# A change to a kernel

A Trainium2 kernel in raw Bass. Each change is traced through the code before it is run; then its result is given, and at the end why.

## The inputs

From the reference program:

~~~python
D_MODEL = 1024
BATCH = 1
SEQ = 256
DEPTH = 2
RMS_EPS = 1e-6
CONV_WIDTH = 4
N_BRANCH = 3
LRU_WIDTH = 1024
LRU_BLOCKS = 16
LRU_BLOCK_DIM = LRU_WIDTH // LRU_BLOCKS
LRU_C = 8.0
GDN_HEADS = 8
GDN_DK = 128
GDN_DV = 128
GDN_QK_WIDTH = GDN_HEADS * GDN_DK
GDN_V_WIDTH = GDN_HEADS * GDN_DV
GDN_CHUNK = 64
RWKV_HEADS = 16
RWKV_HD = 64
RWKV_WIDTH = RWKV_HEADS * RWKV_HD
RWKV_DECAY_RANK = 64
RWKV_ICLR_RANK = 64
RWKV_GATE_RANK = 128
RWKV_GN_EPS = 64e-5
RWKV_SIZES = (RWKV_WIDTH, RWKV_WIDTH, RWKV_WIDTH, RWKV_DECAY_RANK, RWKV_ICLR_RANK, RWKV_GATE_RANK)
RWKV_IN_WIDTH = sum(RWKV_SIZES)
RWKV_OFFSETS = tuple(sum(RWKV_SIZES[:i + 1]) for i in range(len(RWKV_SIZES) - 1))
IN_SIZES = (LRU_WIDTH, LRU_WIDTH, 2 * GDN_QK_WIDTH + GDN_V_WIDTH, GDN_V_WIDTH, GDN_HEADS, GDN_HEADS, RWKV_IN_WIDTH, N_BRANCH * D_MODEL)
IN_WIDTH = sum(IN_SIZES)
IN_OFFSETS = tuple(sum(IN_SIZES[:i + 1]) for i in range(len(IN_SIZES) - 1))
PEER_HEADS = 8
PEER_NKEYS = 128
~~~

The reference program's inputs, by name, type and shape:

~~~text
x: float32 [1, 256, 1024]
norm_mix_w: float32 [2, 1024]
norm_ffn_w: float32 [2, 1024]
final_norm_w: float32 [1024]
w_in: float32 [2, 1024, 12560]
lru_conv_w: float32 [2, 4, 1024]
lru_conv_b: float32 [2, 1024]
lru_w_a: float32 [2, 16, 64, 64]
lru_b_a: float32 [2, 1024]
lru_w_x: float32 [2, 16, 64, 64]
lru_b_x: float32 [2, 1024]
lru_lambda: float32 [2, 1024]
gdn_conv_w: float32 [2, 4, 3072]
gdn_a_log: float32 [2, 8]
gdn_dt_bias: float32 [2, 8]
gdn_norm_w: float32 [2, 128]
rwkv_mu: float32 [2, 3328]
rwkv_w0: float32 [2, 1024]
rwkv_w_up: float32 [2, 64, 1024]
rwkv_a0: float32 [2, 1024]
rwkv_a_up: float32 [2, 64, 1024]
rwkv_g_up: float32 [2, 128, 1024]
rwkv_k_k: float32 [2, 1024]
rwkv_k_a: float32 [2, 1024]
rwkv_r_k: float32 [2, 16, 64]
rwkv_lnx_w: float32 [2, 1024]
rwkv_lnx_b: float32 [2, 1024]
merge_b: float32 [2, 3072]
p_lru: float32 [2, 1024, 1024]
p_gdn: float32 [2, 1024, 1024]
p_rwkv: float32 [2, 1024, 1024]
w_out: float32 [2, 1024, 1024]
peer_wq: float32 [2, 1024, 2048]
peer_keys: float32 [2, 8, 2, 128, 128]
peer_u: float32 [2, 16384, 1024]
peer_v: float32 [2, 16384, 1024]
~~~

## The kernel

This version passes the check below. Parts that the changes do not touch are left out, as marked.

~~~python
import math
from collections import namedtuple
from contextlib import ExitStack
import concourse.bass as bass
from concourse import mybir
F32 = mybir.dt.float32
U32 = mybir.dt.uint32
F32R = mybir.dt.float32r
ALU = mybir.AluOpType
ACT = mybir.ActivationFunctionType
AX = mybir.AxisListType
P = 128
T = 256
D = 1024
KT = D // P
NB = T // P
# ... lines 17 to 38 left out
        self.sem, self.book, self.name, self.looped, self.n = sem, book, name, looped, 0
# ... lines 40 to 45 left out
    def one(self, label=None):
        self.n += 1
        if label:
            self.book[self.name, label] = self.n
        return 1
# ... lines 51 to 55 left out
    def at(self, label, i=0):
        return (i + 1) * self.per() + self.index(label) if self.looped else self.index(label)
    def before(self, label, i):
        return i * self.per() + self.index(label)
    def now(self, i=0):
        assert self.n > 0
        return (i + 1) * self.per() + self.n if self.looped else self.n
# ... lines 63 to 66 left out
def _program(nc, ctx, A, out, book):
# ... lines 68 to 84 left out
        at = sum(n for other, n in CONST_COLS[:[x for x, _ in CONST_COLS].index(name)])
        v = made_of_shapes[:, at:at + dict(CONST_COLS)[name]]
        return v.rearrange("p (x c) -> p x c", c=P) if kw.get("rows") else v
    ident = const("ident")
    ones = const("ones")
    blk64 = const("blk64")
    upto = const("upto")
    after = const("after")
# ... lines 93 to 105 left out
    banks = [ctx.enter_context(nc.psum_tensor(f"bank{i}", [P, 512], F32)) for i in range(8)]
# ... lines 107 to 129 left out
    ya, yb, yc = base(KT, T), base(KT, T), base(KT, T)
# ... lines 131 to 133 left out
    class MixNorm:
# ... lines 135 to 176 left out
        def scalar(self, a, w, between=lambda n: None):
            V, S, hw, rs = self.V, self.S, self.hw, self.rs
            def weighted(ks):
                for k in ks:
                    a.activation(hw[:, k], h[:, k], ACT.Copy, scale=w[:, k:k + 1]).then_inc(S.sem, S.one(f"hw{k}"))
# ... lines 182 to 184 left out
            a.activation(rs, rs, ACT.Sqrt).then_inc(S.sem, S.one("root"))
            weighted(range(self.FIRST, KT))
            between(1)
        def vector(self, v, between=lambda: None):
            V, E, S, rs = self.V, self.E, self.S, self.rs
            self.square(v, 3).then_inc(V.sem, V.one("sq3"))
            v.wait_ge(E.sem, E.at("ss"))
            v.tensor_scalar(rs, self.ss, 1.0 / D, EPS, ALU.mult, ALU.add).then_inc(V.sem, V.one("ms"))
            between()
            v.wait_ge(S.sem, S.at("root"))
            v.reciprocal(rs, rs).then_inc(V.sem, V.one("rs"))
# ... lines 196 to 222 left out
    def turn(te, ps, n):
        for _ in range(n):
            te.matmul(ps[:, 0:P], ident, ident, start=True, stop=True)
    def project(te, ps, slot, x=None, ks=range(KT)):
        x = xn if x is None else x
        for k in ks:
            mm = te.matmul(ps, ring[:, slot, k * P:(k + 1) * P], x[:, k, :], start=(k == 0), stop=(k == KT - 1))
        return mm
    class Split:
# ... lines 232 to 240 left out
        def rest(self, v, raw, n, parity, halves=(0, 1)):
            for half in halves:
                v.wait_ge(self.high, 2 * n + half + 1)
                v.tensor_tensor(f32r(w_parts[:, 1, parity, self.cols(half)]), raw[:, self.cols(half)],
                                w_parts[:, 0, parity, self.cols(half)], ALU.subtract).then_inc(self.low, 1)
        def free(self, sp, n):
            sp.wait_ge(self.low, 2 * n + 2)
        def project(self, te, ps, n, parity, part, x_parts=x_parts):
            for k in range(2 * part, 2 * part + 2):
                self.project_k(te, ps, n, parity, k, x_parts)
        def project_k(self, te, ps, n, parity, k, x_parts=x_parts):
# ... lines 252 to 261 left out
            engine.wait_ge(self.used, self.PRIME + 2 * n + 2)
        def skip(self, engine, sem, n, tiles, prime=0):
            engine.wait_ge(sem, prime + 2 * n)
            engine.sem_inc(sem, 2 * tiles)
    def softplus_exp(a, S, x, e, tag):
# ... lines 267 to 273 stand in the diff
        v.wait_ge(V.sem, V.now())
        v.tensor_tensor(z, z, e, ALU.mult).then_inc(V.sem, V.one())
        v.wait_ge(V.sem, V.now())
# ... lines 277 to 290 stand in the diff
            self.pload = lru_params
            self.par, self.wax = gdn_made.lru_par, gdn_made.lru_gates
            self.small = gdn_made.lru_small
            r = Region(LRU_GATES_AT)
            self.rr, self.ii = r(KT, T), r(KT, T)
# ... lines 296 to 298 left out
            self.c = {n: k for k, n in enumerate(LRU_COLS)}
# ... lines 300 to 314 left out
                k, x = divmod(m, 2)
                bias = self.c[("ba", "bx")[x]]
                a.wait_ge(self.E.sem, self.E.at(self.name(m)))
                a.activation((self.rr, self.ii)[x][:, k, :], banks[self.BANKS[m]][:, 0:T], ACT.Sigmoid, bias=self.par[:, k, bias:bias + 1])\
                    .then_inc(self.S.sem, self.S.one(self.name(m)))
# ... lines 320 to 331 stand in the diff
            for k in ks:
                v.wait_ge(S.sem, S.at(f"r{k}"))
                v.tensor_scalar(rr[:, k, :], rr[:, k, :], spl[:, k:k + 1], LRU_C, ALU.mult, ALU.mult).then_inc(V.sem, V.one(f"nla{k}"))
        def scalar(self, a, tile, decays, rates):
            V, S, rr, aa, bb = self.V, self.S, self.rr, self.aa, self.bb
            a.wait_ge(V.sem, V.at(f"nla{KT - 1}"))
            a.activation(bb, rr, ACT.Tanh).then_inc(S.sem, S.one("tanh"))
            a.activation(aa, rr, ACT.Exp, scale=-1.0).then_inc(S.sem, S.one("a"))
# ... lines 340 to 342 left out
            a.activation(rr, rr, ACT.Exp, scale=-2.0).then_inc(S.sem, S.one("a2"))
# ... lines 344 to 347 left out
            a.activation(ya, ya, ACT.Gelu_apprx_tanh).then_inc(S.sem, S.one("gelu"))
# ... lines 349 to 352 left out
        def vector(self, v, tile, decays):
# ... lines 354 to 363 left out
            for n in range(2):
                ks = slice(n * KT // 2, (n + 1) * KT // 2)
                v.tensor_tensor(bb[:, ks], bb[:, ks], ii[:, ks], ALU.mult).then_inc(V.sem, V.one("bx"))
# ... lines 367 to 375 left out
            v.tensor_tensor(ya, ya, rr, ALU.mult).then_inc(V.sem, V.one("ya"))
# ... lines 377 to 381 left out
    def invert64_pe(te, E, S, V, G, i, NLM, T_, TT, X, bX, bY, bYT, fill, whole=False, apart=False, inside=None):
# ... lines 383 to 416 left out
    def invert64_vec(v, E, V, i, T_, TT, bY, bYT, fill, whole=None):
# ... lines 418 to 445 left out
    lru = Lru()
# ... lines 447 to 475 left out
    def rwkv_phase(l):
# ... lines 477 to 479 left out
        V, S, E, G = steps("rwB_vec", True), steps("rwB_act", True), steps("rwB_pe", True), steps("rwB_pool", True)
        VF, SF, EF = steps("rwF_vec", True), steps("rwF_act", True), steps("rwF_pe", True)
# ... lines 482 to 499 left out
        small = r_(2 * P)
        lmu, lom = r_(2), r_(2)
        Z = r_(3, T)
        assert r_.at_ == LRU_GATES_AT
        WA, SG = r_(T), r_(T)
        (kkr, sq, sg, cs, cm, Pm, Pp, Pi, rs, aa, kk, kf, kp, nb) = (r_(T) for _ in range(14))
# ... lines 506 to 523 left out
        b2, b3, b4, b5, b6, b7 = banks[2:8]
# ... lines 525 to 537 left out
        def sync(sp):
# ... lines 539 to 541 left out
            sp.dma_start(small, A["rwkv_up"][l, 0]).then_inc(loaded[3], 16)
# ... lines 543 to 561 left out
            def other_tiles(i, ahead):
                sp.wait_ge(E.sem, E.before("gate", i))
                sp.dma_start(small, A["rwkv_up"][l, i]).then_inc(loaded[3], 16)
# ... lines 565 to 591 left out
        def pe_piece(te, i, j, first=False):
# ... lines 593 to 601 left out
        def pe_gates(te, i):
            te.wait_ge(loaded[3], 16 * i + 16)
            te.matmul(b5[:, 0:T], small[0:64, 0:P], WA[0:64, :], start=True, stop=True).then_inc(EA.sem, EA.one("w"))
            te.matmul(b6[:, 0:T], small[64:128, 0:P], WA[64:128, :], start=True, stop=True).then_inc(EA.sem, EA.one("a"))
        def pe_sums(te, i):
            te.wait_ge(SA.sem, SA.at(step_of("a", i), i))
            te.wait_ge(VA.sem, VA.at(step_of("sq", i), i))
            te.matmul(b6[:, 0:T], blk64, sq, start=True, stop=True).then_inc(EA.sem, EA.one("ss"))
        def act_gates(a, i):
            a.wait_ge(VA.sem, VA.before("KR", i))
            a.wait_ge(EA.sem, EA.at("a", i))
            a.activation(sg, b5[:, 0:T], ACT.Sigmoid, bias=col(i, "w0")).then_inc(SA.sem, SA.one("sg"))
            a.activation(aa, b6[:, 0:T], ACT.Sigmoid, bias=col(i, "a0")).then_inc(SA.sem, SA.one("a"))
        def act_decays(a, i):
            a.wait_ge(VA.sem, VA.at(step_of("cm", i), i))
            a.activation(Pp, cs, ACT.Exp, scale=-DECAY).then_inc(SA.sem, SA.one("Pp"))
            a.activation(Pm, cm, ACT.Exp, scale=-DECAY).then_inc(SA.sem, SA.one("Pm"))
            a.activation(Pi, cs, ACT.Exp, scale=DECAY).then_inc(SA.sem, SA.one("Pi"))
        def act_roots(a, i):
            a.wait_ge(VA.sem, VA.at(step_of("rs0", i), i))
            a.activation(rs, rs, ACT.Sqrt).then_inc(SA.sem, SA.one("rs"))
        def vec_decays(v, i):
# ... lines 624 to 626 left out
            v.tensor_tensor(cm, cs, sg, ALU.subtract).then_inc(VA.sem, VA.one("cm"))
# ... lines 628 to 630 left out
        def vec_squares(v, i):
            v.wait_ge(VA.sem, VA.at("shift1", i))
            v.tensor_scalar(kkr, Z[:, 1], col(i, "k_k"), None, ALU.mult).then_inc(VA.sem, VA.one())
            v.tensor_tensor(kp, Z[:, 1], kf, ALU.mult).then_inc(VA.sem, VA.one("kp"))
            v.wait_ge(VA.sem, VA.now(i))
            v.tensor_tensor(sq, kkr, kkr, ALU.mult).then_inc(VA.sem, VA.one("sq"))
        def vec_sums(v, i):
            v.wait_ge(EA.sem, EA.at("ss", i))
            v.tensor_scalar(rs, b6[:, 0:T], EPS, None, ALU.add).then_inc(VA.sem, VA.one("rs0"))
        def vec_bonus(v, i):
            v.scalar_tensor_tensor(rk, Z[:, 0], col(i, "r_k"), kp, ALU.mult, ALU.mult).then_inc(VA.sem, VA.one("rk"))
        def vec_roots(v, i, half):
            at = slice(half * P, half * P + P)
            v.wait_ge(SA.sem, SA.at(step_of("rs", i), i))
            v.reciprocal(rs[:, at], rs[:, at]).then_inc(VA.sem, VA.one())
        def vec_key(v, i):
            v.wait_ge(VA.sem, VA.now(i))
            v.tensor_tensor(kk, kkr, rs, ALU.mult).then_inc(VA.sem, VA.one())
# ... lines 649 to 658 left out
        def vec_queries(v, i):
            two = lambda x: x.rearrange("p (b c) -> p b c", b=NB)
            v.tensor_tensor(KR[:, :, 1], two(Z[:, 0]), two(Pp), ALU.mult).then_inc(VA.sem, VA.one())
# ... lines 662 to 666 left out
        def pe_side(te, i, what, ks, more):
            ps = f_bank[int(what[1])]
            for k in ks:
                if k == 0:
                    if what == "f1":
                        te.wait_ge(SF.sem, SF.before("f3", i))
                    elif what == "f0":
                        te.wait_ge(*((VA.sem, VA.at("shift1", i + 1)) if more else lru.gate_done(9)))
                    elif what == "f2":
                        te.wait_ge(*((VA.sem, VA.at("shift2", i + 1)) if more else lru.gate_done(12)))
                    else:
                        te.wait_ge(SF.sem, SF.at({"f3": "f0", "f4": "f2"}[what], i))
                n = SIDES.index(what)
                if n < 2:
                    if k % (KT // 2) == 0:
                        te.wait_ge(side_rest, 4 * i + 2 * n + k // (KT // 2) + 1)
                    w_hi, w_lo = f32r(side_high[:, n, k * P:(k + 1) * P]), f32r(side_low[:, n, k * P:(k + 1) * P])
                    x_hi, x_lo = (f32r(x_parts[:, x, k]) for x in range(2))
                    te.matmul(ps, w_hi, x_hi, start=(k == 0), stop=False)
                    te.matmul(ps, w_hi, x_lo, start=False, stop=False)
                    mm = te.matmul(ps, w_lo, x_hi, start=False, stop=(k == KT - 1))
                    if k == KT - 1:
                        mm.then_inc(EF.sem, EF.one(what))
                else:
                    W.project_k(te, ps, tile(what, i), parity(what, i), k)
# ... lines 692 to 712 left out
        def pool_side_rest(g, i, n):
            for half in range(2):
                g.wait_ge(side_rounded, 4 * i + 2 * n + half + 1)
                g.tensor_tensor(f32r(side_low[:, n, W.cols(half)]), ring[:, F_SLOT + n, W.cols(half)],
                                side_high[:, n, W.cols(half)], ALU.subtract).then_inc(side_rest, 1)
        def act_side(a, i, n):
# ... lines 719 to 722 left out
            if n == 0:
                a.activation(ya[:, i], f_bank[n], ACT.Copy).then_inc(SF.sem, SF.one("f0"))
            elif n == 1:
                a.activation(yb[:, i], f_bank[n], ACT.Identity, bias=lru_par[:, i, lc["cb"]:lc["cb"] + 1],
                             scale=lru_par[:, i, lc["w3"]:lc["w3"] + 1]).then_inc(SF.sem, SF.one("f1"))
# ... lines 728 to 737 left out
        def act_piece(a, i, s):
            if s == 2:
                a.wait_ge(V.sem, V.before("bv", i))
                a.wait_ge(E.sem, E.before("vT", i))
# ... lines 742 to 744 left out
            a.activation(Z[:, s, :], ps_of(s, i), ACT.Copy, scale=col(i, "om_" + "rkv"[s])).then_inc(SA.sem, SA.one(f"z{s}"))
# ... lines 746 to 749 left out
        def pe_body(te, i, more):
            def fill(lev, y):
                if more:
                    pe_piece(te, i + 1, 2 * lev + y)
                elif lev and y == 0:
                    if lev == 1:
                        te.wait_ge(SF.sem, SF.before("f4", i))
                        te.wait_ge(VF.sem, VF.at("tap3", i))
                        te.wait_ge(lru.pload, 32)
# ... lines 759 to 774 left out
            mm.then_inc(E.sem, E.one("vT"))
            te.matmul(b6[:, T:2 * T], small[:, P:2 * P], SG, start=True, stop=True).then_inc(E.sem, E.one("gate"))
# ... lines 777 to 810 left out
            def first_fill(lev, y):
                if (lev, y) == (1, 0):
                    te.matmul(b7[:, 0:T], blk64, rk, start=True, stop=True).then_inc(E.sem, E.one("bonus"))
# ... lines 814 to 835 left out
            for q in range(T // CH):
                b, hf = divmod(q, 2)
                if q:
# ... lines 839 to 843 left out
                    if q == 1 and not more:
                        te.wait_ge(*lru.gate_done(10))
                    te.matmul(b5[:, 0:P], KR[:, b, 0], St, start=True, stop=True).then_inc(E.sem, E.one(f"R{q}"))
# ... lines 847 to 917 left out
        def act_body(a, i, more):
# ... lines 919 to 951 left out
            a.activation(BK, b5[:, :].rearrange("p (m c) -> p m c", m=4), ACT.Copy).then_inc(S.sem, S.one("BK"))
            a.wait_ge(E.sem, E.at("vT", i))
# ... lines 954 to 958 left out
            a.activation(gt, b6[:, T:2 * T], ACT.Copy).then_inc(S.sem, S.one("gate"))
# ... lines 960 to 963 left out
            a.activation(T_, b5[:, 0:4 * CH].rearrange("p (m c) -> p m c", m=4), ACT.Copy).then_inc(S.sem, S.one("invT"))
            a.wait_ge(E.sem, E.at("AV", i))
            a.activation(AVO, b6[:, :].rearrange("p (m c) -> p m c", m=4), ACT.Copy).then_inc(S.sem, S.one("AVO"))
            invert64_act(a, E, S, i, X, b2, fill)
            for q in range(T // CH):
                a.wait_ge(E.sem, E.at(f"U{q}", i))
                rows = halves[q % 2]
                a.activation(UX[rows, q % 2], b7[rows, 0:P], ACT.Copy).then_inc(S.sem, S.one(f"U{q}"))
# ... lines 972 to 993 left out
        def scalar(a):
            norm.scalar(a, norm_w[:, 2 * l], lambda n: act_round(a, 0, "k", halves=(n,)))
            a.activation(norm.root, ones[:, 0:1], ACT.Tanh).then_inc(S0.sem, S0.one("table"))
            def high(half):
                ks = slice(half * KT // 2, (half + 1) * KT // 2)
                norm.half_ready(a, half)
                a.activation(f32r(x_parts[:, 0, ks]), xn[:, ks], ACT.Copy).then_inc(x_high, 1)
            def lora(s):
                a.wait_ge(V0.sem, V0.at(f"z{s}"))
                a.activation((WA, SG)[s], (rk, kf)[s], ACT.Copy, scale=lom[:, s:s + 1]).then_inc(S0.sem, S0.one(f"l{s}"))
# ... lines 1004 to 1030 left out
        def vec_body(v, i, more):
            def fill(n):
                if more and n == 2:
                    vec_decays(v, i + 1)
                if n == 2:
                    if more:
                        vec_piece(v, i + 1, 0)
# ... lines 1038 to 1043 stand in the diff
                    vec_piece(v, i + 1, 1)
# ... lines 1045 to 1050 stand in the diff
                    vec_rest(v, i, "f0", (1,))
            if more:
                VA.begin()
            VF.begin()
            V.begin()
            for x, (dst, bk) in enumerate(((G1, (b2, b4)), (G2, (b3, b7)))):
                v.wait_ge(E.sem, E.at(f"g{x}", i))
                for hh in range(2):
                    v.tensor_tensor(dst[:, 2 * hh:2 * hh + 2].rearrange("p b x c -> p b (x c)"),
                                    bk[hh][:, 0:NB * P].rearrange("p (b c) -> p b c", b=NB),
                                    rmask64.rearrange("p x c -> p (x c)").unsqueeze(1).to_broadcast([P, NB, P]),
                                    ALU.mult).then_inc(V.sem, V.one(f"m{x}{hh}"))
                if x == 0:
                    v.wait_ge(V.sem, V.now(i))
                    v.tensor_tensor(TT, G1[:, :, 0], lmask64[:, 0].unsqueeze(1).to_broadcast([P, 4, CH]), ALU.mult)\
                        .then_inc(V.sem, V.one())
                    v.wait_ge(V.sem, V.now(i))
                    v.tensor_tensor(TT, TT, ident64.unsqueeze(1).to_broadcast([P, 4, CH]), ALU.add)\
# ... lines 1069 to 1073 left out
            v.tensor_tensor(bv, b7[:, 0:T], Z[:, 2], ALU.mult).then_inc(V.sem, V.one("bv"))
            if more:
                vec_rest(v, i + 1, "k")
            v.wait_ge(S.sem, S.at("invT", i))
            invert64_vec(v, E, V, i, T_, TT, b3, b4, fill)
            def out_add(q):
                b, hf = divmod(q, 2)
                rows = halves[hf]
# ... lines 1082 to 1089 stand in the diff
                if q:
                    v.wait_ge(E.sem, E.at(f"R{q}", i))
                    v.tensor_tensor(Rs[rows], b5[rows, 0:P], AVO[rows, b], ALU.add).then_inc(V.sem, V.one(f"R{q}"))
                    if not more:
                        lru.vector_logs(v, range(3 * q - 3, min(3 * q, KT)))
# ... lines 1095 to 1107 left out
            bc = lambda x: x.unsqueeze(2).to_broadcast([P, 4, HD])
# ... lines 1109 to 1124 left out
            v.reciprocal(va4, va4).then_inc(V.sem, V.one())
# ... lines 1126 to 1132 left out
            v.tensor_scalar(y, b4[:, 0:T], col(i, "ln_w"), col(i, "ln_b"), ALU.mult, ALU.add).then_inc(V.sem, V.one("y0"))
# ... lines 1134 to 1136 left out
            v.tensor_tensor(yc[:, i], y, gt, ALU.mult).then_inc(V.sem, V.one("y2"))
# ... lines 1138 to 1144 left out
        def vector(v):
            norm.vector(v, lambda: vec_rest(v, 0, "k", (0,)))
            def whole(s):
                v.wait_ge(E0.sem, E0.at(f"lora{s}"))
                v.tensor_tensor((rk, kf)[s], banks[2 + s][:, 0:T], norm.rs, ALU.mult).then_inc(V0.sem, V0.one(f"z{s}"))
# ... lines 1150 to 1154 left out
            def low(half):
                ks = slice(half * KT // 2, (half + 1) * KT // 2)
                norm.half_ready(v, half)
                v.wait_ge(x_high, half + 1)
                v.tensor_tensor(f32r(x_parts[:, 1, ks]), xn[:, ks], x_parts[:, 0, ks], ALU.subtract).then_inc(x_low, 1)
# ... lines 1160 to 1176 left out
            v.tensor_scalar(kkr, Z[:, 1], col(0, "k_k"), None, ALU.mult).then_inc(VA.sem, VA.one())
# ... lines 1178 to 1186 left out
            v.tensor_tensor(kp, Z[:, 1], kf, ALU.mult).then_inc(VA.sem, VA.one())
# ... lines 1188 to 1227 left out
    def gdn_phase(l, rwkv):
# ... lines 1229 to 1231 left out
        V, S, E, G = steps("gdB_vec", True), steps("gdB_act", True), steps("gdB_pe", True), steps("gdB_pool", True)
        VG, EG = steps("gdG_vec", True), steps("gdG_pe", True)
# ... lines 1234 to 1241 left out
        st = r_(4, 4)
        GZ = r_(2, T)
        rs = r_(8)
# ... lines 1245 to 1247 left out
        GB = r_(2, 4, P)
        RB = r_(8, P)
        KQ = r_(4, 2, P)
        KN, DT = r_(4, P), r_(4, P)
        assert r_.at_ == lru.gates_end
        Z = r_(8, T)
        assert r_.at_ == LRU_DECAYS_AT
        DTs, DTi, eg, nkbe, qe = (r_(4, P) for _ in range(5))
        NLT, QKT, Kt, Vt = r_(4, P), r_(4, P), r_(4, P), r_(4, P)
# ... lines 1257 to 1265 left out
        b2, b3, b4, b5, b6, b7 = banks[2:8]
        four = lambda b: b[:, :].rearrange("p (m c) -> p m c", m=4)
        qs = Z[:, 0:2].rearrange("p h (b c) -> p (h b) c", b=NB)
        ks = Z[:, 2:4].rearrange("p h (b c) -> p (h b) c", b=NB)
        bc4 = lambda x: x.unsqueeze(1).to_broadcast([P, 4, P])
        def sync(sp):
# ... lines 1272 to 1274 left out
            for i in range(1, NI):
# ... lines 1276 to 1281 left out
                if i > 1:
                    sp.wait_ge(EG.sem, EG.before("g3", i - 1))
                    tile_g(sp, l, i - 1, 3)
                for n in range(3):
                    sp.wait_ge(EG.sem, EG.before(f"g{n}", i))
# ... lines 1287 to 1290 left out
            sp.wait_ge(EG.sem, EG.before("g3", NI - 1))
# ... lines 1292 to 1295 left out
            for n in range(4):
                sp.wait_ge(EG.sem, EG.at(f"g{n}", NI - 1))
# ... lines 1298 to 1301 left out
        ps_g = [banks[n % 2][:, 0:T] for n in range(4)]
        def pe_piece(te, i, s, parts=range(4), first=False):
            for part in parts:
# ... lines 1305 to 1313 left out
                if first:
                    mm = project(te, ps_of(s, i), s % 4, ks=range(2 * part, 2 * part + 2))
                    if part == 3:
                        mm.then_inc(EA.sem, EA.one(f"z{s}"))
                else:
                    W.project(te, ps_a[s], 8 * i + s, s % 2, part)
        def act_round(a, i, s):
            a.wait_ge(loaded[s % 4], 32 * i + 16 * (s // 4) + 16)
# ... lines 1322 to 1328 stand in the diff
            elif n == 1:
                te.wait_ge(VG.sem, VG.before("g3", i))
            elif n == 2:
                te.wait_ge(VG.sem, VG.at("g0", i))
            elif more:
# ... lines 1334 to 1340 stand in the diff
            v.tensor_tensor(z, z, ps_g[n], ALU.mult).then_inc(VG.sem, VG.one(f"g{n}"))
        def act_piece(a, i, s, first=False):
            if s == 0:
                a.wait_ge(V.sem, V.before("kb", i))
                a.wait_ge(E.sem, E.before("vT", i))
# ... lines 1346 to 1349 left out
            if s < 6:
                w3 = par[:, 2 * i + s % 2, 4 * (s // 2) + 3:4 * (s // 2) + 4]
                a.activation(Z[:, s, :], ps_of(s, i), ACT.Copy, scale=w3).then_inc(SA.sem, SA.one(f"z{s}"))
            else:
                a.activation(Z[:, s, :], ps_of(s, i), ACT.Copy).then_inc(SA.sem, SA.one(f"z{s}"))
        def vec_piece(v, i, s):
# ... lines 1356 to 1358 left out
            for sh in (1, 2, 3):
# ... lines 1360 to 1362 left out
                v.scalar_tensor_tensor(Z[:, s, sh:T], ps_of(s, i)[:, 0:T - sh], par[:, 2 * i + s % 2, tap:tap + 1],
                                       Z[:, s, sh:T], ALU.mult, ALU.add).then_inc(VA.sem, VA.one(f"tap{sh}_{s}"))
        def pe_body(te, i, more):
            def fill(n, y):
# ... lines 1367 to 1369 left out
                    pe_piece(te, i + 1, n, (range(3), range(3, 4))[y])
                elif n and (y == 0 or n > 5):
                    if (n, y) == (1, 0):
                        te.wait_ge(VG.sem, VG.at("g1", i))
                    turn(te, ps_g[1], 2)
# ... lines 1375 to 1400 stand in the diff
            mm.then_inc(E.sem, E.one("kT"))
            te.wait_ge(V.sem, V.at("kb", i))
            for q in range(4):
                bk = (b2, b3)[q // 2]
                mm = te.matmul(bk[:, (q % 2) * T:(q % 2 + 1) * T], KN[:, q], KQ[:, q], start=True, stop=True)
                if q % 2:
                    mm.then_inc(E.sem, E.one(f"g{q // 2}"))
            pe_side(te, i, 2, more)
            te.wait_ge(S.sem, S.at("eg", i))
            te.wait_ge(V.sem, V.at("TT0", i))
            te.sem_inc(passed, 1)
            for q in range(4):
                for rows in halves:
                    mm = te.matmul(b4[rows, q * CH:(q + 1) * CH], TT[rows, q], ident64[rows], start=True, stop=True)
# ... lines 1415 to 1421 left out
            invert64_pe(te, E, S, V, G, i, NLM, T_, TT, X, b5, b2, b3, level_fill, whole=True, apart=True)
            te.wait_ge(V.sem, V.at("inv5T", i))
            te.sem_inc(passed, 1)
            for q in range(4):
                mm = te.matmul(b5[64:128, q * CH:(q + 1) * CH], NLT[0:64, q, 64:128], T_[0:64, q], start=True, stop=True)
# ... lines 1427 to 1436 left out
            te.wait_ge(S.sem, S.at("Vt", i))
            two = lambda b: b[:, 0:2 * P].rearrange("p (h c) -> p h c", h=2)
            for hh in range(2):
                mm = te.matmul(two(b6)[:, hh], TW[:, 2 * hh], Vt[:, 2 * hh], start=True, stop=True)
# ... lines 1441 to 1443 left out
            for hh in range(2):
                mm = te.matmul(two(b4)[:, hh], Kt[:, 2 * hh], Us[:, hh], start=True, stop=True)
            mm.then_inc(E.sem, E.one("S"))
            for hh in range(2):
                mm = te.matmul(two(b7)[:, hh], QKT[:, 2 * hh], Us[:, hh], start=True, stop=True)
            mm.then_inc(E.sem, E.one("O0"))
            te.wait_ge(S.sem, S.at("S", i))
            for hh in range(2):
                mm = te.matmul(two(b5)[:, hh], nkbe[:, 2 * hh + 1], St[:, hh], start=True, stop=True)
            mm.then_inc(E.sem, E.one("R"))
            fill(7, 1)
            te.wait_ge(V.sem, V.at("R", i))
            for hh in range(2):
                mm = te.matmul(two(b6)[:, hh], TW[:, 2 * hh + 1], Rs[:, hh], start=True, stop=True)
# ... lines 1458 to 1464 left out
            pe_side(te, i, 3, more)
            te.wait_ge(V.sem, V.at("on", i))
            for hh in range(2):
                for b in range(NB):
                    mm = te.transpose(four(b3)[:, 2 * hh + b], O[:, b, hh], ident)
            mm.then_inc(E.sem, E.one("yT"))
            if not more:
                turn(te, b4, 5)
            E.end()
            EG.end()
        def tensor(te):
            te.wait_ge(pload, 64)
            E.prime(te)
            EG.prime(te)
# ... lines 1479 to 1486 left out
            te.wait_ge(*lru.gate_done(2 * KT - 1))
            for s in range(8):
                if s == 3:
                    te.wait_ge(V0.sem, V0.at("g"))
                    te.matmul(b3[:, 0:16], upto, GA[:, 0], start=True, stop=True)
# ... lines 1492 to 1494 left out
            te.wait_ge(lru.V.sem, lru.V.at("ya"))
# ... lines 1496 to 1499 left out
        def act_body(a, i, more):
# ... lines 1501 to 1503 left out
                if more:
                    act_piece(a, i + 1, n)
            if more:
                SA.begin()
# ... lines 1508 to 1526 stand in the diff
            a.wait_ge(E.sem, E.at("T0", i))
            a.activation(T_, b4[:, 0:4 * CH].rearrange("p (m c) -> p m c", m=4), ACT.Copy).then_inc(S.sem, S.one("invT"))
            fill(0)
            invert64_act(a, E, S, i, X, b5, fill)
            a.wait_ge(E.sem, E.at("inv6X", i))
            a.activation(X[64:128], b5[64:128, 0:4 * CH].rearrange("p (m c) -> p m c", m=4), ACT.Copy).then_inc(S.sem, S.one("inv6X"))
# ... lines 1533 to 1535 left out
            a.activation(Us, two(b6), ACT.Copy).then_inc(S.sem, S.one("U0"))
            a.wait_ge(E.sem, E.at("S", i))
            a.activation(St, two(b4), ACT.Copy).then_inc(S.sem, S.one("S"))
            a.wait_ge(E.sem, E.at("O0", i))
            a.activation(O[:, 0], two(b7), ACT.Copy).then_inc(S.sem, S.one("O0"))
            a.wait_ge(E.sem, E.at("U1", i))
            a.activation(Us, two(b6), ACT.Copy).then_inc(S.sem, S.one("U1"))
# ... lines 1543 to 1550 left out
        def scalar(a):
            def decays():
                a.activation(ea, rows[:, 0], ACT.Exp).then_inc(S0.sem, S0.one("ea"))
# ... lines 1554 to 1557 left out
            def rates():
# ... lines 1559 to 1563 left out
                a.activation(GA[:, 3], b3[:, 16:32], ACT.Exp).then_inc(S0.sem, S0.one("erev"))
# ... lines 1565 to 1570 left out
            lru.scalar(a, lambda s: act_piece(a, 0, s, first=True), decays, rates)
# ... lines 1572 to 1575 left out
        def vec_body(v, i, more):
# ... lines 1577 to 1579 left out
                if more:
                    vec_piece(v, i + 1, n)
            if more:
                VA.begin()
            VG.begin()
# ... lines 1585 to 1592 stand in the diff
                vec_rest(v, i + 1, 0)
            v.wait_ge(E.sem, E.at("ss", i))
# ... lines 1595 to 1607 stand in the diff
            v.scalar_tensor_tensor(KQ[:, :, 1], qs, GDN_SCALE, four(b3), ALU.mult, ALU.mult).then_inc(V.sem, V.one())
# ... lines 1609 to 1614 stand in the diff
            v.tensor_tensor(DTi, DT, bc4(gmask[:, 1]), ALU.mult).then_inc(V.sem, V.one())
            v.wait_ge(V.sem, V.now(i))
            for x, bk in enumerate((b2, b3)):
                ps = bk[:, :].rearrange("p (m x c) -> p m x c", m=2, x=2)
                v.wait_ge(E.sem, E.at(f"g{x}", i))
# ... lines 1620 to 1622 left out
            for rows in halves:
                v.tensor_tensor(TT[rows], NLT[rows, :, rows], lmask64[rows, 0].unsqueeze(1).to_broadcast([CH, 4, CH]), ALU.mult)\
                    .then_inc(V.sem, V.one())
            v.wait_ge(V.sem, V.now(i))
            v.tensor_tensor(TT, TT, ident64.unsqueeze(1).to_broadcast([P, 4, CH]), ALU.add).then_inc(V.sem, V.one("TT0"))
# ... lines 1628 to 1630 left out
            for x, bk in enumerate((b2, b3)):
                ps = bk[:, :].rearrange("p (m x c) -> p m x c", m=2, x=2)
                v.tensor_tensor(QKT[:, 2 * x:2 * x + 2], ps[:, :, 1], DTi[:, 2 * x:2 * x + 2], ALU.mult)\
                    .then_inc(V.sem, V.one("QKT"))
            v.wait_ge(S.sem, S.at("eg", i))
            v.scalar_tensor_tensor(nkbe, KQ[:, :, 0], -1.0, eg, ALU.mult, ALU.mult).then_inc(V.sem, V.one())
            v.tensor_tensor(qe, KQ[:, :, 1], eg, ALU.mult).then_inc(V.sem, V.one("qe"))
# ... lines 1638 to 1644 left out
            v.wait_ge(E.sem, E.at("R", i))
            v.wait_ge(S.sem, S.at("Vt", i))
            v.tensor_tensor(Rs, two(b5), Vt.rearrange("p (h b) c -> p h b c", h=2)[:, :, 1], ALU.add).then_inc(V.sem, V.one("R"))
            fill(7)
            v.wait_ge(S.sem, S.at("O1", i))
            v.tensor_tensor(eg, O4, O4, ALU.mult).then_inc(V.sem, V.one())
            v.wait_ge(V.sem, V.now(i))
            v.tensor_reduce(va4, eg, AX.X, ALU.add).then_inc(V.sem, V.one())
# ... lines 1653 to 1655 left out
            v.reciprocal(va4, va4).then_inc(V.sem, V.one())
            v.wait_ge(V.sem, V.now(i))
            v.tensor_tensor(O4, O4, va4.unsqueeze(2).to_broadcast([P, 4, P]), ALU.mult).then_inc(V.sem, V.one("on"))
# ... lines 1659 to 1666 left out
        def vector(v):
            def decays():
# ... lines 1669 to 1672 left out
                softplus_log(v, V0, al, e0, z0, z1, m0, e0)
# ... lines 1674 to 1726 left out
    def ffn_weighted(a, S, l, k):
        a.activation(ffn_hw[:, k], h[:, k], ACT.Copy, scale=norm_w[:, 2 * l + 1, k:k + 1]).then_inc(S.sem, S.one(f"hw{k}"))
    merge_rows, merge_act, merge_split = steps("wo_vec"), steps("mg_act"), Split("mg")
    PLAIN, MERGE_TILES = 2, 2 * KT - 2
    def merge_phase(l):
        V, V2, S = steps("mg_vec"), merge_rows, merge_act
        E, V0 = steps("mg_pe"), steps("mg0_vec")
# ... lines 1734 to 1754 left out
        def tensor(te):
            te.sem_inc(W.used, W.PRIME)
            for s in range(PLAIN):
                te.wait_ge(merge_loaded[s], 16)
                project(te, banks[s][:, 0:T], s, yb).then_inc(E.sem, E.one(f"z{s}"))
# ... lines 1760 to 1795 left out
        def vector(v):
            for n in range(2):
                v.wait_ge(y_high, n + 1)
                v.tensor_tensor(f32r(x_parts[:, 1, some(n)]), yb[:, some(n)], x_parts[:, 0, some(n)], ALU.subtract).then_inc(y_low, 1)
# ... lines 1800 to 1858 left out
    def peer_topk_phase(l, gate):
# ... lines 1860 to 1862 left out
        V, S, E = steps("tk_vec"), peer_slots, steps("tk_pe")
# ... lines 1864 to 1889 left out
        def gpsimd(g):
            g.wait_ge(SN.sem, SN.at("hw7"))
            g.wait_ge(VN.sem, VN.at("rs"))
            scaled(g, slice(BY_VEC, KT)).then_inc(GN.sem, GN.one("x"))
        def vector(v):
# ... lines 1895 to 1915 left out
            v.reciprocal(ffn_rs, ffn_rs).then_inc(VN.sem, VN.one("rs"))
# ... lines 1917 to 1919 left out
            for i in range(NB):
# ... lines 1921 to 1933 left out
                v.tensor_tensor(gate, best, best[:, :, 0:1].to_broadcast([P, PH, TOPK]), ALU.subtract).then_inc(V.sem, V.one(f"e{i}"))
# ... lines 1935 to 1958 left out
                v.reciprocal(gsum, gsum).then_inc(V.sem, V.one())
                v.wait_ge(V.sem, V.now())
                v.tensor_tensor(gate, gate, gsum.unsqueeze(2).to_broadcast([P, PH, TOPK]), ALU.mult).then_inc(V.sem, V.one(f"gate{i}"))
# ... lines 1962 to 1973 left out
        def scalar(a):
# ... lines 1975 to 1977 left out
            def weights_out(i):
                a.wait_ge(V.sem, V.at(f"e{i}"))
                a.activation(out_gate[i], out_gate[i], ACT.Exp, scale=ffn_rs_tok[:, i:i + 1]).then_inc(S.sem, S.one(f"exp{i}"))
# ... lines 1981 to 2017 left out
        def tensor(te):
# ... lines 2019 to 2053 left out
            te.wait_ge(VN.sem, VN.at("rs"))
# ... lines 2055 to 2065 left out
            for i in range(NB):
                for m in (range(EARLY_FIRST), range(EARLY_FIRST, EARLY))[i]:
                    early(m)
                for n, src in enumerate((out_e1, out_e2, out_gate)):
# ... lines 2070 to 2074 left out
                    te.transpose(slot_banks[n][:, 0:P], flat(src[i]), ident).then_inc(E.sem, E.one(f"t{n}_{i}"))
# ... lines 2076 to 2078 left out
    def peer_gate_phase(l, expert):
# ... lines 2080 to 2127 left out
        def weigh(a_, i, r):
            a_.wait_ge(cols_vec, FIRST + 8 * i + r + 1)
            for u in range(4):
                a_.activation(cols(r)[:, u], cols(r)[:, u], ACT.Copy, scale=slotg[:, bass.ds(32 * i + 4 * r + u, 1)]).then_inc(cols_act, 1)
# ... lines 2132 to 2135 left out
        def scalar(a_):
            def group(i, r):
# ... lines 2138 to 2143 left out
                if r % 4 == 3:
                    n = r // 4
                    a_.wait_ge(tile_done, FIRST + 2 * i + n + 1)
                    a_.activation(kept[:, bass.ds(2 * i + n, 1)], banks[4 + n][:, 0:T].unsqueeze(1), ACT.Gelu_apprx_tanh).then_inc(tile_out, 1)
# ... lines 2148 to 2162 left out
    def peer_expert_phase(l):
# ... lines 2164 to 2327 left out
        def vector(v):
            def low_u(a, r):
                for n in range(2):
                    v.wait_ge(u_high, FIRST + 2 * (a + r) + n + 1)
                    v.tensor_tensor(f32r(u_lo[:, half(n)]), u_raw[:, r % 2, half(n)], u_hi[:, half(n)], ALU.subtract).then_inc(u_low, 1)
            def low_v(kind, a, r, halves=range(2)):
                values_left(v, kind, a, r, halves)
            def low_act(kind, a, r):
                s = r % 2
                v.wait_ge(a_high, FIRST + base[kind] + a + r + 1)
                v.tensor_tensor(f32r(act_low[:, s]), act[s] if kind != "early" else GATES[:, of(FIRST_EARLY + a, r)].rearrange("p j t -> p (j t)"),
                                act_high[:, s], ALU.subtract).then_inc(a_low, 1)
            def kept_step(a, r):
                v.wait_ge(a_low, FIRST + a + r - 1)
                v.tensor_tensor(act[r % 2].unsqueeze(1), kept[:, of(a, r)], GATES[:, of(a, r)], ALU.mult).then_inc(gated, 1)
# ... lines 2343 to 2345 left out
            def low_x(a, r):
                v.wait_ge(x_high, FIRST + a + r + 1)
                v.tensor_tensor(f32r(xlow[:, of(a, r)]), xf[:, of(a, r)], xhigh[:, of(a, r)], ALU.subtract).then_inc(x_low, 1)
# ... lines 2349 to 2357 left out
            def new_step(a, r):
                v.wait_ge(gelu, FIRST + a + r + 1)
                v.tensor_tensor(act[r % 2].unsqueeze(1), act[r % 2].unsqueeze(1), GATES[:, of(KEPT + a, r)], ALU.mult).then_inc(gated, 1)
# ... lines 2361 to 2484 left out
    with nc.Block() as block:
# ... lines 2486 to 2496 left out
        def _(sp):
            for half in range(2):
                ks = slice(half * KT // 2, (half + 1) * KT // 2)
# ... lines 2500 to 2530 left out
    at = 0
# ... lines 2532 to 2592 left out
~~~

## The check

Each version is built for the chip and then run in the instruction-level simulator with its race detector on. The run must end, and the outputs must be finite and agree with the reference within bounds. A version can fail by a data race, a semaphore race, a deadlock, NaN or inf, wrong values, a read of memory that it has not written, or a refusal by the build. The simulator fills memory that was never written with NaN and refuses most reads of bytes that still belong to an earlier tile.

## Change 1, to the kernel above

~~~diff
--- before.py
+++ after.py
@@ -267,7 +267,7 @@
         a.activation(e, x, ACT.Abs).then_inc(S.sem, S.one())
         a.wait_ge(S.sem, S.now())
         a.activation(e, e, ACT.Exp, scale=-1.0).then_inc(S.sem, S.one(tag + "_e"))
-    def softplus_log(v, V, x, e, z, z2, p, m):
+    def softplus_log_begin(v, V, e, z, z2, p):
         v.tensor_scalar(z, e, 2.0, None, ALU.add).then_inc(V.sem, V.one())
         v.wait_ge(V.sem, V.now())
         v.reciprocal(z, z).then_inc(V.sem, V.one())
@@ -277,14 +277,20 @@
         v.tensor_tensor(z2, z, z, ALU.mult).then_inc(V.sem, V.one())
         v.wait_ge(V.sem, V.now())
         v.tensor_scalar(p, z2, 1.0 / 17, None, ALU.mult).then_inc(V.sem, V.one())
-        for k in range(7, 0, -1):
+    def softplus_log_terms(v, V, z2, p, ks):
+        for k in ks:
             v.wait_ge(V.sem, V.now())
             v.scalar_tensor_tensor(p, p, 1.0 / (2 * k + 1), z2, ALU.add, ALU.mult).then_inc(V.sem, V.one())
+    def softplus_log_end(v, V, x, z, p, m):
         v.wait_ge(V.sem, V.now())
         v.scalar_tensor_tensor(p, p, 1.0, z, ALU.add, ALU.mult).then_inc(V.sem, V.one())
         v.tensor_scalar(m, x, 0.0, None, ALU.max).then_inc(V.sem, V.one())
         v.wait_ge(V.sem, V.now())
         v.scalar_tensor_tensor(p, p, 2.0, m, ALU.mult, ALU.add).then_inc(V.sem, V.one())
+    def softplus_log(v, V, x, e, z, z2, p, m):
+        softplus_log_begin(v, V, e, z, z2, p)
+        softplus_log_terms(v, V, z2, p, range(7, 0, -1))
+        softplus_log_end(v, V, x, z, p, m)
     class Lru:
         def __init__(self):
             self.V, self.S, self.E = steps("lru_vec"), steps("lru_act"), steps("lru_pe")
@@ -320,12 +326,18 @@
         def scalar_rates(self, a):
             a.wait_ge(self.pload, 32)
             softplus_exp(a, self.S, self.par[:, :, self.c["lam"]], self.small[1], "sp")
-        def vector_rates(self, v):
+        def vector_rates_begin(self, v):
+            x, e, z, z2, p, m = self.small
             v.wait_ge(self.pload, 32)
             v.tensor_scalar(self.small[0], self.par[:, :, self.c["lam"]], -1.0, None, ALU.mult).then_inc(self.V.sem, self.V.one("neg"))
             v.wait_ge(self.S.sem, self.S.at("sp_e"))
             v.wait_ge(self.V.sem, self.V.now())
-            softplus_log(v, self.V, *self.small)
+            softplus_log_begin(v, self.V, e, z, z2, p)
+            softplus_log_terms(v, self.V, z2, p, range(7, 4, -1))
+        def vector_rates_end(self, v):
+            x, e, z, z2, p, m = self.small
+            softplus_log_terms(v, self.V, z2, p, range(4, 0, -1))
+            softplus_log_end(v, self.V, x, z, p, m)
             v.wait_ge(self.V.sem, self.V.now())
         def vector_logs(self, v, ks):
             V, S, spl, rr = self.V, self.S, self.small[4], self.rr
@@ -1038,6 +1050,7 @@
                         vec_rest(v, i + 1, "v")
                     else:
                         W.skip(v, W.low, tile("r", NI), 3)
+                        lru.vector_rates_begin(v)
                 if more and n == 3:
                     vec_factors(v, i + 1)
                 if more and n == 4:
@@ -1045,6 +1058,8 @@
                     vec_squares(v, i + 1)
                 if n == 4:
                     vec_rest(v, i, "f0", (0,))
+                    if not more:
+                        lru.vector_rates_end(v)
                 if more and n == 4:
                     vec_sums(v, i + 1)
                 if n == 5:
@@ -1082,8 +1097,6 @@
                 v.wait_ge(E.sem, E.at(f"O{q}", i))
                 v.wait_ge(S.sem, S.at("AVO", i))
                 v.tensor_tensor(O[rows, b], O[rows, b], OB[hf][rows, 0:P], ALU.add).then_inc(V.sem, V.one(f"o{q}"))
-            if not more:
-                lru.vector_rates(v)
             for q in range(T // CH):
                 b, hf = divmod(q, 2)
                 rows = halves[hf]
@@ -1322,7 +1335,7 @@
             W.round(a, ring[:, s % 4], 8 * i + s, s % 2)
         def vec_rest(v, i, s):
             W.rest(v, ring[:, s % 4], 8 * i + s, s % 2)
-        def pe_side(te, i, n, more):
+        def pe_side(te, i, n, more, ks=range(KT)):
             te.wait_ge(loaded_g[n], 16 * i + 16)
             if n == 0:
                 te.wait_ge(SA.sem, SA.at("z7", i))
@@ -1334,7 +1347,9 @@
                 te.wait_ge(SA.sem, SA.at("z6", i + 1))
             else:
                 te.wait_ge(VG.sem, VG.at("g1", i))
-            project(te, ps_g[n], 4 + n, (ya, yc)[n // 2]).then_inc(EG.sem, EG.one(f"g{n}"))
+            mm = project(te, ps_g[n], 4 + n, (ya, yc)[n // 2], ks)
+            if ks[-1] == KT - 1:
+                mm.then_inc(EG.sem, EG.one(f"g{n}"))
         def vec_side(v, i, n):
             v.wait_ge(EG.sem, EG.at(f"g{n}", i))
             z = zg[:, (0, 2)[n // 2], 2 * i + n % 2]
@@ -1375,26 +1390,26 @@
             EG.begin()
             E.begin()
             pe_side(te, i, 0, more)
-            turn(te, b6, 5)
+            pe_side(te, i, 1, more, range(0, 2))
             te.wait_ge(V.sem, V.before("y", i))
             te.wait_ge(V.sem, V.at("sq", i))
             for n in range(8):
                 h, b = divmod(n, NB)
                 mm = te.matmul(b2[:, n:n + 1], sq[:, h, b * P:(b + 1) * P], ones[:, 0:1], start=True, stop=True)
             mm.then_inc(E.sem, E.one("ss"))
-            for x, (bk, m) in enumerate(((b4, upto), (b5, ident))):
-                for q in range(4):
-                    mm = te.matmul(four(bk)[:, q], GB[:, x, q], m, start=True, stop=True)
-                mm.then_inc(E.sem, E.one(("gcrow", "brow")[x]))
             for q in range(4):
                 mm = te.transpose(four(b7)[:, q], Z[:, 4 + q // 2, (q % 2) * P:(q % 2 + 1) * P], ident)
             mm.then_inc(E.sem, E.one("vT"))
+            for x, bk in enumerate((b4, b5)):
+                for q in range(4):
+                    mm = te.transpose(four(bk)[:, q], st[:, (2, 1)[x], q:q + 1].to_broadcast([P, P]), ident)
+                mm.then_inc(E.sem, E.one(("gcrow", "brow")[x]))
             te.wait_ge(V.sem, V.at("RB", i))
             for x, bk in enumerate((b2, b3)):
                 for q in range(4):
-                    mm = te.matmul(four(bk)[:, q], RB[:, (4, 0)[x] + q], ident, start=True, stop=True)
+                    mm = te.transpose(four(bk)[:, q], rs[:, (4, 0)[x] + q:(4, 0)[x] + q + 1].to_broadcast([P, P]), ident)
                 mm.then_inc(E.sem, E.one(("rsk", "rsq")[x]))
-            pe_side(te, i, 1, more)
+            pe_side(te, i, 1, more, range(2, KT))
             te.wait_ge(V.sem, V.at("KN", i))
             for q in range(4):
                 mm = te.transpose(four(b6)[:, q], KN[:, q], ident)
@@ -1508,19 +1523,19 @@
             S.begin()
             a.wait_ge(SA.sem, SA.at("z7", i))
             a.wait_ge(VA.sem, VA.at("tap3_5", i))
+            a.activation(Z[:, 0:6], Z[:, 0:6], ACT.Silu).then_inc(S.sem, S.one("silu"))
             a.wait_ge(V.sem, V.before("y", i))
-            a.activation(Z[:, 0:6], Z[:, 0:6], ACT.Silu).then_inc(S.sem, S.one("silu"))
             a.activation(GZ, Z[:, 6:8], ACT.Silu).then_inc(S.sem, S.one("siluz"))
             if more:
                 act_round(a, i + 1, 0)
             a.wait_ge(V.sem, V.at("rs0", i))
             a.activation(rs, rs, ACT.Sqrt).then_inc(S.sem, S.one("rs"))
+            a.wait_ge(E.sem, E.at("gcrow", i))
+            a.activation(eg, four(b4), ACT.Exp).then_inc(S.sem, S.one("eg"))
+            for q in range(4):
+                a.activation(Vt[:, q], four(b7)[:, q], ACT.Copy, scale=st[:, 1, q:q + 1]).then_inc(S.sem, S.one("Vt"))
             a.wait_ge(V.sem, V.at("DT0", i))
             a.activation(DT, DT, ACT.Exp).then_inc(S.sem, S.one("DT"))
-            a.activation(eg, four(b4), ACT.Exp).then_inc(S.sem, S.one("eg"))
-            a.wait_ge(E.sem, E.at("vT", i))
-            for q in range(4):
-                a.activation(Vt[:, q], four(b7)[:, q], ACT.Copy, scale=st[:, 1, q:q + 1]).then_inc(S.sem, S.one("Vt"))
             a.wait_ge(E.sem, E.at("kT", i))
             for q in range(4):
                 a.activation(Kt[:, q], four(b6)[:, q], ACT.Copy, scale=st[:, 3, q:q + 1]).then_inc(S.sem, S.one("Kt"))
@@ -1585,8 +1600,6 @@
             V.begin()
             v.wait_ge(S.sem, S.before("Kt", i))
             v.tensor_copy(st, GA[:, :, bass.ds(4 * i, 4)]).then_inc(V.sem, V.one("st"))
-            v.wait_ge(V.sem, V.now(i))
-            v.tensor_copy(GB, st[:, 0:2].unsqueeze(3).to_broadcast([P, 2, 4, P])).then_inc(V.sem, V.one("GB"))
             v.wait_ge(S.sem, S.at("silu", i))
             v.tensor_tensor(sq, Z[:, 0:4], Z[:, 0:4], ALU.mult).then_inc(V.sem, V.one("sq"))
             if more:
@@ -1595,13 +1608,7 @@
             v.tensor_scalar(rs, b2[:, 0:8], EPS, None, ALU.add).then_inc(V.sem, V.one("rs0"))
             vec_side(v, i, 0)
             v.wait_ge(S.sem, S.at("rs", i))
-            v.reciprocal(rs, rs).then_inc(V.sem, V.one())
-            v.wait_ge(V.sem, V.now(i))
-            v.tensor_copy(RB, rs.unsqueeze(2).to_broadcast([P, 8, P])).then_inc(V.sem, V.one("RB"))
-            v.wait_ge(E.sem, E.at("gcrow", i))
-            for q in range(4):
-                v.tensor_scalar(DT[:, q], four(b4)[:, q], st[:, 2, q:q + 1], 0.0, ALU.subtract, ALU.min)\
-                    .then_inc(V.sem, V.one("DT0"))
+            v.reciprocal(rs, rs).then_inc(V.sem, V.one("RB"))
             v.wait_ge(E.sem, E.at("rsk", i))
             v.tensor_tensor(KN, ks, four(b2), ALU.mult).then_inc(V.sem, V.one("KN"))
             v.wait_ge(E.sem, E.at("rsq", i))
@@ -1609,6 +1616,10 @@
             v.wait_ge(V.sem, V.now(i))
             v.wait_ge(E.sem, E.at("brow", i))
             v.tensor_tensor(KQ[:, :, 0], KN, four(b5), ALU.mult).then_inc(V.sem, V.one("kb"))
+            v.wait_ge(E.sem, E.at("gcrow", i))
+            for q in range(4):
+                v.tensor_scalar(DT[:, q], four(b4)[:, q], st[:, 2, q:q + 1], 0.0, ALU.subtract, ALU.min)\
+                    .then_inc(V.sem, V.one("DT0"))
             vec_side(v, i, 1)
             v.wait_ge(S.sem, S.at("DT", i))
             v.tensor_tensor(DTs, DT, bc4(gmask[:, 0]), ALU.mult).then_inc(V.sem, V.one())
~~~

### Trace

1. The hunks in order.
- H1, H2: `softplus_log` is cut into begin, terms and end; a wrapper keeps the old call.
- H3: `vector_rates` becomes `vector_rates_begin` and `vector_rates_end` on `lru.small`, `lru.V`, `lru.S` "sp_e".
- H4 to H6: these calls move from after `invert64_vec` into rwkv `fill(2)` and `fill(4)`, last trip only.
- H7, H8: gdn `pe_side` takes `ks`; "g{n}" fires only when `ks` ends at 7.
- H9, PE: `turn(te, b6, 5)` is replaced by side 1, k = 0..1, into `banks[1]`; "vT" (b7) moves ahead of "gcrow" (b4) and "brow" (b5); these and "rsk", "rsq" (b2, b3) become transposes of broadcast columns of `st` and `rs`; side 1 finishes with k = 2..7.
- H10, ACT: "silu" moves above the wait on V "y"; "eg" and "Vt" move above "DT0", behind E "gcrow".
- H11 to H13, DVE: `GB` and `RB` copies go; label "RB" moves to the reciprocal; "DT0" moves after "kb".

2. Softplus. Terms run 7,6,5 then 4,3,2,1, the old order. Each term opens with `v.wait_ge(V.sem, V.now())` on `lru.V`, which only lru code advances, so term 4 waits for term 5. `vector_logs` reads `small[4]` in the q loop, after `vector_rates_end` and its closing wait.

3. Can the earlier wait on "sp_e" hang? DVE now stops there inside the inversion. The call site of `scalar_rates` in rwkv `act_body` is left out, so no cycle is shown. The comparable gate work on PE sits in `fill` at `lev == 1` behind `lru.pload`; this remains the one unprinted dependency.

4. Side 1 split over `banks[1]`. `project` sets `start=(k == 0)`, so k = 0 clears the bits, and k = 2..7 accumulate. Does any `start=True` hit bank 1 between the halves? Between them PE writes b2, b7, b4, b5, b2, b3. `turn(te, ps_g[1], 2)` lives in `fill`, after "g1". The Trainium skill, "PSUM — Partial Sum Buffer", says a first matmul clears bits only in the bank holding its output. The group survives. Counts on EG stay one per side: range(0,2) ends at 1, no increment; range(2,8) ends at 7.

5. Who frees bank 1 before the early start? Banks: g0, g2 in bank 0; g1, g3 in bank 1. For n = 1, `te.wait_ge(VG.sem, VG.before("g3", i))` covers the previous reader, and runs in the first half too. Does "g3" of trip i-1 need PE work of trip i? `loaded_g[1]` at 16i+16 needs `EG.before("g1", i)`, from the earlier trip. If `ps_a` uses banks 0 and 1, "z7" of trip i is awaited in side 0 just before, and pieces of i+1 start only in later fills.

6. Values of the new transposes. Input `st[:, c, q:q+1]` broadcast is [128,128] with in[p,j] = st[p,c,q]; output out[j,p] = st[p,c,q]. For "brow": old out[j,p] = sum over r of GB[r,1,q,j]·ident[r,p] = st[p,1,q]; new uses `(2, 1)[1]` = 1, equal. For "gcrow": old out[j,c] = sum of st[r,0,q]·upto[r,c], the running sum at c. New reads st[c,2,q]. Is slot 2 that sum? `te.matmul(b3[:, 0:16], upto, GA[:, 0])` yields out[c,n] = sum of upto[r,c]·GA[r,0,n], the same sum, and DT subtracts `st[:, 2, q]` from the row, which needs that quantity per partition. The copy into `GA[:, 2]` is left out. "rsk" takes columns 4..7, "rsq" 0..3, as `RB[:, (4, 0)[x] + q]` did; column 7 is the last of `r_(8)`.

7. Legality. The operand is fp32 in SBUF, dim 0 steps partitions, free step 0. Output is fp32 PSUM, 128 columns, four per bank. The Trainium skill does not say whether a zero-step operand is accepted by a PE transpose; a refusal remains possible and is not shown.

8. PE now reads `st` directly. Write before read: DVE issues "st", then "sq" later; PE waits `V.at("sq", i)`. The count on `V.sem` passes "sq" only with both increments, since later ones ("rs0") need E "ss". Overwrite in trip i+1: guarded by `S.before("Kt", i+1)`. Kt(i) waits on E "kT", issued after "brow"; the skill page "TensorE: Matmul & The Clock Gate" states matmuls complete in program order. PE's reads are done.

9. PE reads `rs`. It waits on "RB", now the reciprocal itself. The dropped `V.now` wait served only the removed copy. Next write "rs0" of i+1 follows DVE's waits on "rsk" and "rsq" in trip i.

10. ACT "eg" and "Vt". `E.at("gcrow")` lies after "vT" in the new order, so b7 is written; the removed "vT" wait is covered. `st` for Vt reaches ACT through "rs0". The rewrite of `eg` (used as square scratch last trip) follows `V.before("y")`.

11. Bank b4, two readers. ACT "eg" reads b4 and DVE "DT0" reads b4. Formerly ACT waited on "DT0" first. Now DT0 waits on E: "rsk", "rsq", "brow", "gcrow". PE up to those waits on V "RB", which needs S "rs", issued before "eg". Nothing links "eg" to DT0. The PSUM page warns that two engines reading one bank and quadrant collide on the chip. Both are reads, and the passing code holds no evidence either way; whether the detector flags read against read is not shown. Next write of b4 ("T0") waits on "eg" and "TT0", after DT0.

12. "silu" above the "y" wait. It writes `Z[:, 0:6]` in place after SA "z7" and VA "tap3_5" of trip i. Old readers of Z were fenced in `act_piece` by "kb" and "vT" before, and "kb" still follows KN and the q product. `GZ` keeps its wait on "y". `sq` now may be written earlier, but DVE reaches it only after its own trip i-1 work.

13. Cycles. ACT: rs, gcrow, eg, Vt, DT0, DT, kT. DVE: RB, rsk, KN, rsq, kb, DT0, g1, DT. PE: RB, side 1, KN, kT, kb. DT0 needs nothing from ACT past "rs"; g1 needs only RB. No loop forms.

14. Weighing. Values, counts and write orders hold. No certain fault is printed. Possible ones, ranked: the unordered ACT and DVE reads of b4, then a refused broadcast operand, then the unseen "sp_e" site. The riskiest new written-data access is PE reading `st`, closed by `te.wait_ge(V.sem, V.at("sq", i))` and `S.before("Kt", i)`. The b4 pair involves no write, so a pass is forecast, narrowly.

Verdict before the run: it passes the check (chance of passing: 55 in 100).

### Result

The version failed with a data race.

~~~text
PsumBankConflict: PSUM bank conflict (core 0): DVE READ(bank4) and the earlier Activation READ(bank4) both use PSUM bank 4, partitions 0-31, and nothing orders them: the earlier instruction is Activation instruction #448 and engine DVE is only synchronized with Activation instructions through #447.
Prior Instruction I-3711 : ACT Activation wait:S[gdB_pe]>=R[Activation_tmp_3708] out=[dt.float32@arena_set+16588:[[32768, 128], [1, 512]]] in=[dt.float32@bank4_set:[[512, 128], [1, 512]], 0, 1, 0] func=ActivationFunctionType.Exp  update:S[gdB_act]++1
Current Instruction I-4822 : DVE TensorScalarPtr wait:S[gdB_pe]>=R[DVE_tmp_4819] out=[dt.float32@arena_set+13004:[[32768, 128], [1, 128]]] in=[dt.float32@bank4_set:[[512, 128], [1, 128]], dt.float32@arena_set+8392:[[32768, 128], [1, 1]], 0] op0=AluOpType.subtract reverse0=False op1=AluOpType.min reverse1=False apply_transpose=False is_tensor_scalar_addr=False is_scalar_tensor_tensor=False is_tensor_tensor_scan=False negate_second_output=False  update:S[gdB_vec]++1
~~~

## Trying a fix

Step 11 found this fault. Activation #448 is the "eg" Exp reading `four(b4)`; I-4822 is a DVE "DT0" subtract. Synchronization through #447, the "rs" Sqrt, matches the step's chain. DVE must wait for "eg" before "DT0"; no other printed bank read has this slip.

~~~diff
--- before.py
+++ after.py
@@ -1618,4 +1618,5 @@
             v.tensor_tensor(KQ[:, :, 0], KN, four(b5), ALU.mult).then_inc(V.sem, V.one("kb"))
             v.wait_ge(E.sem, E.at("gcrow", i))
+            v.wait_ge(S.sem, S.at("eg", i))
             for q in range(4):
                 v.tensor_scalar(DT[:, q], four(b4)[:, q], st[:, 2, q:q + 1], 0.0, ALU.subtract, ALU.min)\
~~~

The wait puts all four "DT0" reads after the "eg" read of b4. ACT reaches "eg" from "rs0" and "gcrow", neither of which needs "DT0", so no cycle forms. No increment or space is added, so every count stands. The remaining risk is a fault this conflict hid, either in the unprinted lines or in the later use of the moved reads and split side. Chance of passing: 88 in 100.

The patched version passed the check.

The pass confirms that ordering "DT0" after "eg" removes the bank 4 conflict and that no hidden fault stops the check; the patched version was not run on a chip. The patch cures the fault. It gives up the overlap of the two bank 4 reads, which had to go, and keeps every move of the change. The kept "gcrow" wait adds no order in time, since "eg" already follows "gcrow".

## Why change 1 failed

The rule that decides the case is in the message and in the Trainium skill, "PSUM — Partial Sum Buffer": two different engines may not access one bank and quadrant unordered, read against read included.

In the passing kernel `a.wait_ge(V.sem, V.at("DT0", i))` stood above "eg", so DVE finished its b4 reads first.

A chip would be harmed when the two reads overlap (not run): that page reports status 1004 and mostly wrong data for colliding readers.

The trace in hindsight. Step 11 found the pair and cited the PSUM page's warning that two readers of one bank collide. It then left the case open with "whether the detector flags read against read is not shown", and step 14 dismissed it: "The b4 pair involves no write, so a pass is forecast, narrowly." The unchecked assumption was that a race needs a write. The check counted this PSUM bank conflict as a data race, and the cited page counts ScalarE-read with VectorE-read explicitly.

Step 11 noted that ACT formerly waited on "DT0" first, but drew nothing from it: the diff moved "eg" above the wait that ordered exactly these two reads. The order is missing on every schedule, so the fault should have ranked as certain, and step 14's "No certain fault is printed" is false. The broadcast operand and the "sp_e" site both stand in the patched version, which passed, so neither was a fault in the simulator.

To carry over. When a change moves an access to a PSUM bank across a wait, or drops such a wait, list every other engine that touches the same bank and quadrant and require an order between the accesses, such as a semaphore chain. Two unordered reads from different engines on one bank and quadrant conflict just as a write would.
